# A change to a kernel

A Trainium2 kernel in raw Bass. Each change is traced through the code before it is run; then its result is given, and at the end why.

## The inputs

From the reference program:

~~~python
D_MODEL = 1024
BATCH = 1
SEQ = 512
DEPTH = 2
DEC_BATCH = 8
DEC_SEQ = 1
PAST_LEN = 4096
PAGE_SIZE = 128
GDN_HEADS = D_MODEL // 128
GDN_DK = 128
GDN_DV = 128
GDN_DIM = GDN_HEADS * GDN_DK
CONV_W = 4
GDN_CHUNK = 64
GDN_IN = 4 * GDN_DIM + 2 * GDN_HEADS
MLA_HEADS = D_MODEL // 128
Q_LORA = D_MODEL // 2
KV_LORA = D_MODEL // 4
NOPE_DIM = 128
ROPE_DIM = 64
QK_DIM = NOPE_DIM + ROPE_DIM
V_DIM = 128
MLA_IN = Q_LORA + KV_LORA + ROPE_DIM
ROPE_THETA = 10000.0
ATTN_BLOCK = 128
SOFTMAX_SCALE = QK_DIM ** -0.5
PEER_HEADS = 8
N_KEYS = 128
N_EXPERTS = N_KEYS * N_KEYS
PEER_TOPK = 16
PEER_QDIM = 256
PEER_HALF = PEER_QDIM // 2
PEER_BLOCK = 128
EPS = 1e-6
N_GDN = (DEPTH + 1) // 2
N_MLA = DEPTH // 2
kernel_name = 'hybrid_gdn_mla_peer_step'
~~~

The reference program's inputs, by name, type and shape:

~~~text
x_prompt: float32 [1, 512, 1024]
x_sample: float32 [8, 1, 1024]
cache_latent: float32 [1, 320, 128, 256]
cache_krope: float32 [1, 320, 128, 64]
cache_kscale: float32 [1, 320, 128, 8]
page_table: int32 [8, 32]
state_ssm: float32 [1, 8, 8, 128, 128]
state_conv: float32 [1, 8, 3, 3072]
norm_mix: float32 [2, 1024]
norm_ffn: float32 [2, 1024]
gdn_w_in: float32 [1, 1024, 4112]
gdn_conv_w: float32 [1, 4, 3072]
gdn_a_log: float32 [1, 8]
gdn_dt_bias: float32 [1, 8]
gdn_out_norm: float32 [1, 128]
gdn_w_out: float32 [1, 1024, 1024]
mla_w_in: float32 [1, 1024, 832]
mla_cq_norm: float32 [1, 512]
mla_ckv_norm: float32 [1, 256]
mla_w_uq: float32 [1, 512, 1536]
mla_q_norm: float32 [1, 192]
mla_k_norm: float32 [1, 192]
mla_w_uk: float32 [1, 256, 8, 128]
mla_w_uv: float32 [1, 256, 8, 128]
mla_w_out: float32 [1, 1024, 1024]
peer_w_q: float32 [2, 1024, 2048]
peer_sub_keys: float32 [2, 8, 2, 128, 128]
peer_u: float32 [2, 16384, 1024]
peer_v: float32 [2, 16384, 1024]
~~~

## The kernel

This version passes the check below. Parts that the changes do not touch are left out, as marked.

~~~python
from contextlib import ExitStack
import concourse.bass as bass
from concourse import mybir
ALU = mybir.AluOpType
ACT = mybir.ActivationFunctionType
AX = mybir.AxisListType
F32 = mybir.dt.float32
U32 = mybir.dt.uint32
ds = bass.ds
P = 128
D = 1024
KD = D // P
SEQ = 512
NT = SEQ // P
NS = 8
ROWS = SEQ + NS
H = 8
HD = 128
# ... lines 19 to 28 left out
TOPK = 16
# ... lines 30 to 33 left out
RING = 8
# ... lines 35 to 37 left out
def after(eng, *waits):
    for sem, value in waits:
        if not isinstance(value, int) or value > 0:
            eng.wait_ge(sem, value)
# ... lines 42 to 47 left out
apart = Apart()
class Core:
    def __init__(self, nc, ctx, ins, outs):
        self.nc, self.ctx, self.i, self.o = nc, ctx, ins, outs
        self.n = 0
        self.phase = 0
        apart.idle = nc.alloc_semaphore("idle")
        self.x = self.sbuf(ctx, "x", [P, NT, D])
        self.xs = self.sbuf(ctx, "xs", [NS, D])
# ... lines 57 to 60 left out
    def sbuf(self, ctx, name, shape, dtype=F32):
# ... lines 62 to 68 left out
        self.core, self.per = core, per
# ... lines 70 to 73 left out
    def at(self, name, i, k):
        return self.sems[name], i * self.per[name] + k
# ... lines 76 to 83 left out
def norm(core, gain, xn, xns, xnT):
    nc = core.nc
    T = NT + 1
    with Marks(core, "norm", gain=16, sum=T, root=T, inv=2 * T, row=T, turned=2 * T, copied=T, copied2=T) as s, ExitStack() as ctx:
        g = core.sbuf(ctx, "gain", [P, D])
        junk = core.sbuf(ctx, "junk", [P, D])
        stat = core.sbuf(ctx, "stat", [P, 3, NT + 1])
        bank = [core.psum(ctx, "turn", [P, 4, P]) for _ in range(4)]
        def normed(t):
            return xn[:, t, :] if t < NT else xns[:, :]
        with nc.Block() as block:
            @block.sync
            def _(sp):
                sp.dma_start(g[:, :], gain.to_broadcast([P, D])).then_inc(s["gain"], 16)
            @block.scalar
            def _(act):
                for t in range(NT + 3):
# ... lines 101 to 109 left out
                    if t >= 2:
                        n = rows_of(core, t - 2)[1]
                        act.wait_ge(s["turned"], 2 * (t - 2) + 1)
                        act.activation(xnT[:, 0:4, P * (t - 2):P * (t - 2) + n], bank[2 * (t % 2)][:, :, :n], ACT.Copy).then_inc(s["copied"], 1)
            @block.vector
            def _(dve):
                for t in range(NT + 2):
                    if t <= NT:
                        x, n = rows_of(core, t)
                        dve.wait_ge(s["sum"], t + 1)
                        dve.tensor_scalar(stat[:n, 1, t:t + 1], stat[:n, 0, t:t + 1], 1.0 / D, EPS, ALU.mult, ALU.add).then_inc(s["inv"], 1)
# ... lines 121 to 126 left out
                    if t:
                        n = rows_of(core, t - 1)[1]
                        dve.wait_ge(s["turned"], 2 * (t - 1) + 2)
                        dve.tensor_copy(xnT[:, 4:8, P * (t - 1):P * (t - 1) + n], bank[2 * ((t - 1) % 2) + 1][:, :, :n]).then_inc(s["copied2"], 1)
# ... lines 131 to 147 left out
def gdn_in(core, xnT, F, Fs, taps, ba):
    nc = core.nc
    W = 4
    NC, PAD = KINDS * H, CW - 1
    PART = ROWS // 2
    with Marks(core, "gdn", **{f"landed{w}": 16 for w in range(W)}, small=48, made=1, raw=1, sraw=1, kept=1, conved=1, silu=1,
               sconv=1, stored=32, bas=1, bac=2, zero=3) as s, ExitStack() as ctx:
        landed = [s[f"landed{w}"] for w in range(W)]
# ... lines 156 to 166 left out
        with nc.Block() as block:
            @block.sync
            def _(sp):
# ... lines 170 to 172 left out
                for c in range(W):
                    sp.dma_start(w[:, c, :, :], core.i["w_gdn"][c]).then_inc(landed[c], 16)
                with sp.Fori(1, NC // W) as i:
                    for c in range(W):
                        after(sp, (made, i * W + (c - W + 1)))
                        sp.dma_start(w[:, c, :, :], core.i["w_gdn"][ds(i * W + c, 1), :, :, :].rearrange("o p k n -> (o p) k n")).then_inc(landed[c], 16)
# ... lines 179 to 184 left out
            def _(pe):
                pe.wait_ge(small, 48)
                for t in range(NT + 1):
                    n = P if t < NT else NS
                    for k in range(KD):
                        last = pe.matmul(pba[:n, t, :], xnT[:, k, P * t:P * t + n], wba[:, k, :], start=k == 0, stop=k == KD - 1)
                last.then_inc(bas, 1)
                with pe.Fori(0, NC // W) as i:
                    for c in range(W):
                        after(pe, (landed[c], (i + 1) * 16), (raw, i * W + max(c - 1, 0)))
                        for k in range(KD):
                            for r in range(2):
                                last = pe.matmul(acc[c % 2][:, r, :], w[:, c, k, :], xnT[:, k, PART * r:PART * r + PART], start=k == 0, stop=k == KD - 1)
# ... lines 198 to 249 left out
def gdn_gate(core, ba, cols, srep, gout):
    nc = core.nc
    N = NT * H
    with Marks(core, "gate", inp=32, step=17, acts=6, summed=2) as s, ExitStack() as ctx:
# ... lines 254 to 325 left out
def gdn_norm(core, F, cols):
    nc = core.nc
    B = 4
    with Marks(core, "norms", square=1, summed=1, root=1, inv=2) as s, ExitStack() as ctx:
# ... lines 330 to 354 left out
def gdn_seq(core, F, cols, gout):
# ... lines 356 to 364 left out
    with Marks(core, "seq", rowed=8, staged=2, summed=2, diff=4, decay=4, masks=4, normed=6, signed=2,
# ... lines 366 to 368 left out
               gated=2) as s, ExitStack() as ctx:
# ... lines 370 to 377 left out
        S = two("S", (P, NT + 1, P))
        st = two("st", (P, 3, NT))
        pA, pB, pC, pD = ([core.psum(ctx, n, [P, NT, P]) for _ in range(2)] for n in ("pA", "pB", "pC", "pD"))
        at = s.at
        with nc.Block() as block:
# ... lines 383 to 404 left out
            def _(act):
                with act.Fori(0, H // 2) as i:
                    for a in range(2):
                        h = 2 * i + a
                        apart(act, at("turned", i, 0))
# ... lines 410 to 555 left out
def gdn_dec(core, Fs, srep, gout, os):
    nc = core.nc
    G, N = 4, H * NS
    with Marks(core, "dec", square=3, sums=2, root=2, prep=7, staged=4, landed0=16, landed1=16, u_made=2, tmp=6,
               o_made=2, o_out=2, stored=32, post=6) as s, ExitStack() as ctx:
        at = s.at
# ... lines 562 to 578 left out
        with nc.Block() as block:
            @block.sync
            def _(sp):
                def states(i, a):
                    sp.dma_start(S0[a][:, :, :], core.i["state_ssm"][ds((2 * i + a) * G, G), :, :].rearrange("j k v -> k j v")).then_inc(s[f"landed{a}"], 16)
# ... lines 584 to 596 left out
            def _(act):
# ... lines 598 to 601 left out
                with act.Fori(0, N // G // 2) as i:
                    for a in range(2):
                        apart(act, at("u_made", i, 0))
# ... lines 605 to 614 left out
            def _(pe):
# ... lines 616 to 618 left out
                with pe.Fori(0, N // G // 2) as i:
                    for a in range(2):
                        after(pe, (s[f"landed{a}"], i * 16 + 16), at("staged", i, 2 * a + 2), at("tmp", i, 0))
# ... lines 622 to 659 left out
def out_proj(core, rows, weight):
    nc = core.nc
    HALF = D // 2
    B = 4
    with Marks(core, "out", landed0=16, landed1=16, made=1, added=1) as s, ExitStack() as ctx:
        w = core.sbuf(ctx, "w", [P, KD, D])
        bank = [core.psum(ctx, "bank", [P, HALF]) for _ in range(B)]
        with nc.Block() as block:
            @block.sync
            def _(sp):
                for c in range(2):
                    sp.dma_start(w[:, :, HALF * c:HALF * c + HALF], weight.rearrange("(k p) n -> p k n", p=P)[:, :, HALF * c:HALF * c + HALF]).then_inc(s[f"landed{c}"], 16)
            @block.tensor
            def _(pe):
                for c in range(2):
                    pe.wait_ge(s[f"landed{c}"], 16)
# ... lines 676 to 692 left out
GRP_C = 4
# ... lines 694 to 712 left out
        self.pick = sb(ctx, "pick", [n, 2, TOPK])
        self.low = sb(ctx, "low", [n, 1])
        self.e = sb(ctx, "e", [n, TOPK])
        self.z = sb(ctx, "z", [n, 2])
def top_k(dve, s, name, v, k, scores, counting, index, half):
    n = k.n
    done = [TOP_HALF * half]
    def step(ins):
        ins.then_inc(s[name], 1)
        done[0] += 1
    def then(ins):
        step(ins)
        apart(dve, s.at(name, v, done[0]))
    def best(lots):
        for values, numbers, data, rest in lots:
            last = dve.max(values[:, 0:8], data)
            (then if data is lots[-1][2] else step)(last)
        for values, numbers, data, rest in lots:
            step(dve.max_index(numbers[:, 0:8], values[:, 0:8], data))
        for values, numbers, data, rest in lots:
            last = dve.match_replace(rest, values[:, 0:8], data, -3.0e38)
            (then if data is lots[-1][2] else step)(last)
        for values, numbers, data, rest in lots:
            last = dve.max(values[:, 8:16], rest)
            (then if data is lots[-1][2] else step)(last)
        for values, numbers, data, rest in lots:
            last = dve.max_index(numbers[:, 8:16], values[:, 8:16], rest)
            (then if data is lots[-1][2] else step)(last)
    def wide(col):
        return col.rearrange("p (a o) -> p a o", o=1).to_broadcast([n, TOPK, TOPK])
    if half == 0:
        best([(k.sv[:, p, :], k.si[:, p, :], scores[:n, p, :], k.rest[:, p, :]) for p in range(2)])
        assert done[0] == TOP_HALF, done[0]
        return
    step(dve.tensor_copy(k.sif[:, :, :], k.si[:, :, :]))
    then(dve.tensor_tensor(k.cand[:, :, :], wide(k.sv[:, 0, :]), k.sv[:, 1:2, :].to_broadcast([n, TOPK, TOPK]), ALU.add))
    best([(k.tv[:, :], k.ti[:, :], k.cand[:, :, :].rearrange("p a b -> p (a b)"), k.crest[:, :, :].rearrange("p a b -> p (a b)"))])
    step(dve.tensor_scalar(k.low[:, :], k.tv[:, 0:1], -1.0, None, ALU.mult))
    assert done[0] == TOP_LOW
    step(dve.tensor_scalar(k.tab[:, 0, :], k.ti[:, :], 4, None, ALU.logical_shift_right))
    then(dve.tensor_scalar(k.tab[:, 1, :], k.ti[:, :], TOPK - 1, None, ALU.bitwise_and))
    then(dve.tensor_copy(k.tabf[:, :, :], k.tab[:, :, :]))
    for p in range(2):
        last = dve.tensor_tensor(k.hit[:, p, :, :], wide(k.tabf[:, p, :]),
                                 counting[:n, :].rearrange("p (o b) -> p o b", o=1).to_broadcast([n, TOPK, TOPK]), ALU.is_equal)
        (then if p else step)(last)
    for p in range(2):
        last = dve.tensor_tensor(k.hit[:, p, :, :], k.hit[:, p, :, :], k.sif[:, p:p + 1, :].to_broadcast([n, TOPK, TOPK]), ALU.mult)
        (then if p else step)(last)
# ... lines 762 to 768 stand in the diff
    UNITS = NT * H
# ... lines 770 to 776 stand in the diff
        sk = core.sbuf(ctx, "sk", [P, 2 * H, NK])
        counting = core.sbuf(ctx, "counting", [P, TOPK])
        same = core.sbuf(ctx, "same", [P, NS, NS])
        ring = core.sbuf(ctx, "ring", [P, RING, 2 * D])
        k = TopK(core, ctx, P)
        idx = [core.sbuf(ctx, "idx", [P, TOPK], U32) for _ in range(2)]
        gate = core.sbuf(ctx, "gate", [P, TOPK])
        gated = [core.sbuf(ctx, "gated", [P, TOPK, P]) for _ in range(2)]
        hs = [core.sbuf(ctx, "hs", [P, TOPK]) for _ in range(2)]
        hg = [core.sbuf(ctx, "hg", [P, TOPK]) for _ in range(2)]
        diag = core.sbuf(ctx, "diag", [P, RING, P])
        ks = TopK(core, ctx, NS)
        sidx = core.sbuf(ctx, "sidx", [NS, H * TOPK])
        sgate = core.sbuf(ctx, "sgate", [NS, H * TOPK])
        sidxT = core.sbuf(ctx, "sidxT", [P, NS], U32)
        sgateT = core.sbuf(ctx, "sgateT", [P, NS])
        shs = core.sbuf(ctx, "shs", [P, 3, NS])
        sac = core.sbuf(ctx, "sac", [P, NS, NS])
        pS = core.psum(ctx, "pS", [P, 2, NK])
        pT = core.psum(ctx, "pT", [P, 2, NK])
        pq = core.psum(ctx, "pq", [P, SEQ])
        pqs = core.psum(ctx, "pqs", [P, NS])
        po = [core.psum(ctx, "po", [P, D]) for _ in range(2)]
        def turns(eng, head):
            head(0, True, False)
            with eng.Fori(1, H - 1) as h:
                head(h, False, False)
            head(H - 1, False, True)
        with nc.Block() as block:
            @block.sync
            def _(sp):
                for p in range(2):
                    sp.dma_start(w[:, p, :, :], weight[p]).then_inc(s[f"w{p}"], 16)
                sp.dma_start(sk[:, :, :], keys).then_inc(s["inp"], 16)
                sp.dma_start(counting[:, :], core.i["counting"]).then_inc(s["inp"], 16)
                sp.dma_start(same[:, :, :], core.i["same"]).then_inc(s["inp"], 16)
                with sp.Fori(1, H) as h:
                    for p in range(2):
                        after(sp, at("q_made", h - 1, p + 1))
# ... lines 816 to 836 stand in the diff
                    after(act, at("q_made", h, p + 1))
                    if not isinstance(h, int) or h:
                        after(act, at("scored", NT * h - 1, 1), at("sscored", h, 0))
                    act.activation(q[:, p, start:SEQ], pq[:, start:], ACT.Copy).then_inc(s["q_out"], 1)
                    act.activation(q[:, p, SEQ:], pqs[:, :], ACT.Copy).then_inc(s["q_out"], 1)
                def weigh(v):
                    after(act, at("top", v, TOP_LOW), at("gate", v, 0))
                    act.activation(k.e[:, :], k.tv[:, :], ACT.Exp, bias=k.low[:, 0:1], accum_out=k.z[:, 0:1]).then_inc(s["exped"], 1)
                for p in range(2):
                    after(act, (s["q_first"], p + 1))
                    act.activation(q[:, p, 0:P], po[p][:, 0:P], ACT.Copy).then_inc(s["first_out"], 1)
                for p in range(2):
                    queries(0, p, P)
                weigh(0)
                def head(h, first, last):
                    for t in range(NT):
                        u, a = NT * h + t, t % 2
                        if t == 2 and not last:
                            queries(h + 1, 0)
                        for g in range(GRPS):
                            after(act, at("dot", u, GRP_C * (g + 1)))
# ... lines 858 to 865 stand in the diff
                            if g == WEIGH_G and t == 2:
                                after(act, at("stop", h, TOP_LOW), at("sgate", h, 0))
                                act.activation(ks.e[:, :], ks.tv[:, :], ACT.Exp, bias=ks.low[:, 0:1], accum_out=ks.z[:, 0:1]).then_inc(s["sexped"], 1)
                        if t == 2 and not last:
                            queries(h + 1, 1)
                turns(act, head)
                act.wait_ge(s["sdot"], NS)
                act.activation(shs[:, 1, :], shs[:, 0, :], ACT.Gelu).then_inc(s["sgelu"], 1)
            @block.vector
            def _(dve):
                def weighed(v, b):
                    after(dve, at("exped", v, 1))
                    dve.reciprocal(k.z[:, 1:2], k.z[:, 0:1]).then_inc(s["gate"], 1)
                    after(dve, at("gate", v, 1))
                    dve.tensor_scalar(gate[:, :], k.e[:, :], k.z[:, 1:2], None, ALU.mult).then_inc(s["gate"], 1)
                    after(dve, at("gate", v, 2))
                    dve.tensor_tensor(gated[b][:, :, :], core.const[:, C_ID:C_ID + 1, :].to_broadcast([P, TOPK, P]),
                                      gate[:, :].rearrange("p (c o) -> p c o", o=1).to_broadcast([P, TOPK, P]), ALU.mult).then_inc(s["spread"], 1)
                def retrieve(v, b, half):
                    if half == 0:
                        apart(dve, at("scored", v, 1), at("exped", v, 0))
                    top_k(dve, s, "top", v, k, pS, counting, idx[b][:, :], half)
                dve.wait_ge(s["inp"], 48)
                retrieve(0, 0, 0)
                retrieve(0, 0, 1)
                weighed(0, 0)
                def add(u, t):
                    after(dve, at("pv", u, TOPK))
                    dve.tensor_tensor(core.x[:, t, :], po[t % 2][:, :], core.x[:, t, :], ALU.add).then_inc(s["added"], 1)
                def head(h, first, last):
                    for t in range(NT):
                        u, a = NT * h + t, t % 2
                        more = not (last and t == NT - 1)
                        for c in range(TOPK):
                            after(dve, at(f"landed{c % RING}", u, 16 * (c // RING + 1)))
                            dve.scalar_tensor_tensor(ring[:, c % RING, 0:D], ring[:, c % RING, 0:D], 1.0, xn[:, t, :],
                                                     ALU.mult, ALU.mult, accum_out=hs[a][:, c:c + 1]).then_inc(s["dot"], 1)
                            if c == 3 and not more:
                                dve.wait_ge(s["flip"], 1)
                                dve.tensor_copy(sidxT[:, :], pT[:, 0, 0:NS]).then_inc(s["flipped"], 1)
                                dve.tensor_copy(sgateT[:, :], pT[:, 1, 0:NS]).then_inc(s["flipped"], 1)
                            if c == 3 and more:
                                retrieve(u + 1, 1 - a, 0)
                            if c == 7 and more:
                                retrieve(u + 1, 1 - a, 1)
                            if c == 11:
                                if t or not first:
                                    add(u - 1, (t - 1) % NT)
                                if more:
                                    weighed(u + 1, 1 - a)
                            if c == 13 and t == 0:
                                apart(dve, at("sscored", h, 1), at("sexped", h, 0))
# ... lines 918 to 924 left out
                                dve.tensor_scalar(part(sgate, h, TOPK), ks.e[:, :], ks.z[:, 1:2], None, ALU.mult).then_inc(s["sgate"], 1)
                turns(dve, head)
                add(UNITS - 1, NT - 1)
                for b in range(NS):
                    dve.wait_ge(s["rowed"], b + 1)
                    dve.wait_ge(s[f"landed{b}"], 32 * UNITS + 16)
                    dve.scalar_tensor_tensor(ring[:, b, 0:D], ring[:, b, 0:D], 1.0, po[b % 2][:, :], ALU.mult, ALU.mult,
                                             accum_out=shs[:, 0, b:b + 1]).then_inc(s["sdot"], 1)
                dve.wait_ge(s["sgelu"], 1)
                dve.wait_ge(s["flipped"], 2)
                dve.tensor_tensor(shs[:, 2, :], shs[:, 1, :], sgateT[:, :], ALU.mult).then_inc(s["sact"], 1)
                dve.wait_ge(s["sact"], 1)
                dve.tensor_tensor(sac[:, :, :], same[:, :, :], shs[:, 2, :].rearrange("p (b o) -> p b o", o=1).to_broadcast([P, NS, NS]), ALU.mult).then_inc(s["sact"], 1)
                dve.wait_ge(s["spv"], 1)
                dve.tensor_tensor(core.xs[:, :], po[0][:NS, :], core.xs[:, :], ALU.add).then_inc(s["sadded"], 1)
            @block.tensor
            def _(pe):
                def queries(h, p, k0, k1, start=0):
                    if k0 == 0:
                        after(pe, at(f"w{p}", h, 16), at("q_out", h, 2 * p))
                    for j in range(k0, k1):
                        pe.matmul(pq[:, start:], w[:, p, j, :], xnT[:, j, start:SEQ], start=j == 0, stop=j == KD - 1)
                        last = pe.matmul(pqs[:, :], w[:, p, j, :], xnT[:, j, SEQ:ROWS], start=j == 0, stop=j == KD - 1)
                    if k1 == KD:
                        last.then_inc(s["q_made"], 1)
                def score(v, h, t):
                    after(pe, at("q_out", h, 4) if not isinstance(v, int) or v else (s["first_out"], 2), at("top", v, 0))
                    for p in range(2):
                        last = pe.matmul(pS[:, p, :], q[:, p, P * t:P * t + P], sk[:, :, :].rearrange("p s n -> p (s n)")[:, ds(h * (2 * NK) + p * NK, NK)], start=True, stop=True)
                    last.then_inc(s["scored"], 1)
                for p in range(2):
                    pe.wait_ge(s[f"w{p}"], 16)
                    for j in range(KD):
                        last = pe.matmul(po[p][:, 0:P], w[:, p, j, :], xnT[:, j, 0:P], start=j == 0, stop=j == KD - 1)
                    last.then_inc(s["q_first"], 1)
                pe.wait_ge(s["inp"], 48)
                score(0, 0, 0)
                for p in range(2):
                    queries(0, p, 0, KD, P)
                def head(h, first, last_head):
                    for t in range(NT):
                        u, a = NT * h + t, t % 2
                        if t < NT - 1:
                            score(u + 1, h, t + 1)
                        elif not last_head:
                            score(u + 1, h + 1, 0)
                        if t >= 2 or not first:
                            after(pe, at("added", u - 1, 0))
                        if last_head and t == NT - 1:
                            pe.wait_ge(s["sgate"], 2 * H)
# ... lines 975 to 981 stand in the diff
                            last.then_inc(s["pv"], 1)
                            if c == 1 and t == 0:
                                apart(pe, at("stop", h, 0))
                                for p in range(2):
                                    last = pe.matmul(pT[:NS, p, :], q[:, p, SEQ:], sk[:, :, :].rearrange("p s n -> p (s n)")[:, ds(h * (2 * NK) + p * NK, NK)], start=True, stop=True)
                                last.then_inc(s["sscored"], 1)
                            if t == 1 and c % 4 == 3 and not last_head:
                                queries(h + 1, 0, c // 2 - 1, c // 2 + 1)
                            if t == 2 and 3 <= c < 11 and not last_head:
                                queries(h + 1, 1, c - 3, c - 2)
                turns(pe, head)
                pe.wait_ge(s["added"], UNITS)
                for b in range(NS):
                    if b >= 2:
                        pe.wait_ge(s["sdot"], b - 1)
                    for e in range(2):
                        last = pe.matmul(po[b % 2][:, HALF * e:HALF * e + HALF], core.const[:NS, C_ID, b:b + 1].to_broadcast([NS, P]),
# ... lines 999 to 1004 stand in the diff
                last.then_inc(s["spv"], 1)
SCALE = QK ** -0.5
def turned_by(x, cos, sin, t1, t2, rope):
    def half(a, j):
        return a[:, :, j:j + 1, :]
    return [lambda dve: dve.tensor_tensor(t1, x, cos, ALU.mult),
            lambda dve: dve.tensor_tensor(half(t2, 0), half(x, 1), half(sin, 0), ALU.mult),
            lambda dve: dve.tensor_tensor(half(t2, 1), half(x, 0), half(sin, 1), ALU.mult),
            lambda dve: dve.tensor_tensor(rope, t1, t2, ALU.add)]
def mla_in(core, xnT, lat, kr, cqT, ckvT, krTs, cos, sin):
    nc = core.nc
    T = NT + 1
    HR = RD // 2
    with Marks(core, "min", w_q=16, w_k=16, gain=64, proj=1, square=2, mean=1, root=1, inv=1, normed=2, rope=4, turned=1, copied=3,
               stored=32) as s, ExitStack() as ctx:
        at = s.at
        w = core.sbuf(ctx, "w", [P, KD, MIN])
        gq = core.sbuf(ctx, "gq", [P, QL])
        gk = core.sbuf(ctx, "gk", [P, KL])
        junk = core.sbuf(ctx, "junk", [P, QL + KL])
        st = core.sbuf(ctx, "st", [P, T, 3, 2])
        cq = core.sbuf(ctx, "cq", [P, T, QL])
        t1 = core.sbuf(ctx, "t1", [P, T, RD])
        t2 = core.sbuf(ctx, "t2", [P, T, RD])
        pq = [core.psum(ctx, "pq", [P, QL]) for _ in range(2)]
        pk = [core.psum(ctx, "pk", [P, KL + RD]) for _ in range(2)]
        pt = core.psum(ctx, "pt", [P, 4, P])
        pu = core.psum(ctx, "pu", [P, 3, P])
        with nc.Block() as block:
            @block.sync
            def _(sp):
                wd = core.i["w_mla_in"].rearrange("(k p) n -> p k n", p=P)
                sp.dma_start(w[:, :, 0:QL], wd[:, :, 0:QL]).then_inc(s["w_q"], 16)
                sp.dma_start(w[:, :, QL:], wd[:, :, QL:]).then_inc(s["w_k"], 16)
                sp.dma_start(gq[:, :], core.i["g_cq"].to_broadcast([P, QL])).then_inc(s["gain"], 16)
                sp.dma_start(gk[:, :], core.i["g_ckv"].to_broadcast([P, KL])).then_inc(s["gain"], 16)
                sp.dma_start(cos[:, :, :], core.i["cos"]).then_inc(s["gain"], 16)
                sp.dma_start(sin[:, :, :], core.i["sin"]).then_inc(s["gain"], 16)
                sp.wait_ge(s["normed"], 2 * T)
                sp.wait_ge(s["rope"], 4 * T)
                for name, tile in (("lat", lat), ("kr", kr)):
                    sp.dma_start(core.o[name + "_p"].rearrange("(t p) r -> p t r", p=P), tile[:, 0:NT, :]).then_inc(s["stored"], 16)
                    sp.dma_start(core.o[name + "_s"], tile[:NS, NT, :]).then_inc(s["stored"], 16)
                sp.wait_ge(s["stored"], 64)
            @block.tensor
            def _(pe):
                pe.wait_ge(s["w_q"], 16)
                for t in range(T + 1):
                    if t < T:
# ... lines 1054 to 1056 left out
                        for k in range(KD):
                            pe.matmul(pq[t % 2][:n, :], xnT[:, k, P * t:P * t + n], w[:, k, 0:QL], start=k == 0, stop=k == KD - 1)
                        after(pe, (s["w_k"], 16))
                        for k in range(KD):
                            last = pe.matmul(pk[t % 2][:n, :], xnT[:, k, P * t:P * t + n], w[:, k, QL:], start=k == 0, stop=k == KD - 1)
# ... lines 1062 to 1115 left out
def mla_qkv(core, lat, kr, cqT, ckvT, cos, sin, q, kn, kr8, v, ksc, wuv):
# ... lines 1117 to 1119 left out
    with Marks(core, "qkv", w_k=16, w_v=16, w_q=16, gain=32, gains=1, q_made=1, q_out=1, k_made=1, v_made=1, v_out=1, k_square=2, q_square=1, rope=4, stat=11,
               root=2, k_out=3, q_done=2, stored=32) as s, ExitStack() as ctx:
        at = s.at
# ... lines 1123 to 1134 left out
        pv = core.psum(ctx, "pv", [P, H, HD])
        with nc.Block() as block:
# ... lines 1137 to 1148 left out
            def _(pe):
                for t in range(T):
# ... lines 1151 to 1156 left out
                    if t < NT:
                        after(pe, at("v_out", t, 0), (s["w_v"], 16))
                        project(pv[:, :, :].rearrange("p h d -> p (h d)"), 2, ckvT, wuv, H * HD).then_inc(s["v_made"], 1)
# ... lines 1160 to 1164 left out
            def _(act):
                for t in range(T):
                    n = P if t < NT else NS
                    if t < NT:
                        after(act, at("v_made", t, 1))
                        act.activation(v[:n, t, :, :], pv[:n, :, :], ACT.Copy).then_inc(s["v_out"], 1)
# ... lines 1171 to 1230 left out
def mla_seq(core, q, kn, kr8, v, oT):
    nc = core.nc
    with Marks(core, "att", q_staged=4, k_staged=6, q_turned=2, k_turned=2, q_copied=4, k_copied=4, scored=2 * NT, low=2 * NT, exped=2 * NT,
               inv=2 * NT, p_done=2 * NT, p_turned=2 * NT, p_even=NT, p_odd=NT, summed=2, out=2) as s, ExitStack() as ctx:
        at = s.at
# ... lines 1236 to 1246 left out
        with nc.Block() as block:
# ... lines 1248 to 1255 left out
            def _(act):
                with act.Fori(0, H // 2) as i:
                    for a in range(2):
                        apart(act, at("q_turned", i, 0))
# ... lines 1260 to 1275 left out
                    for a in range(2):
                        apart(act, at("summed", i, a + 1))
# ... lines 1278 to 1336 left out
def mla_dec(core, q, ckvT, krTs, ksc, wuv, os):
# ... lines 1338 to 1344 left out
    with Marks(core, "pag", inp=96, step=17, turned=1, lat_made=1, self_made=1,
               idx=2, lc0=16, lc1=16, lr0=16, lr1=16, lk0=16, lk1=16,
               flip=2 * NG, half0=2 * NG, half1=2 * NG, keyr=2 * NG, dotted=2 * NG, lined=2 * NG, staged=4, scored=2, soft0=10, soft1=10, maxed=2, spread=2, exped=4,
               pv=2, v_out=2, v_turned=2, o=6, final=1) as s, ExitStack() as ctx:
        at = s.at
# ... lines 1350 to 1353 left out
        idx = [core.sbuf(ctx, "idx", [P, 1], U32) for _ in range(2)]
# ... lines 1355 to 1370 left out
        S = [core.sbuf(ctx, "S", [P, PER, H]) for _ in range(2)]
# ... lines 1372 to 1391 left out
        with nc.Block() as block:
# ... lines 1393 to 1400 left out
            def _(pool):
                def gather(a, *lots):
                    for dst, src, name in lots:
                        pool.indirect_dma_start(out=flat(dst[a]), out_offset=None, in_=core.i[src],
                                                in_offset=bass.IndirectOffsetOnAxis(ap=idx[a][:, 0:1], axis=0)).then_inc(s[f"{name}{a}"], 16)
                latents, keys, factors = (c, "cache_latent", "lc"), (kr, "cache_krope", "lr"), (ks, "cache_kscale", "lk")
                for a in range(2):
                    pool.wait_ge(s["idx"], a + 1)
                    gather(a, latents, keys, factors)
                with pool.Fori(1, TURNS) as i:
                    for a in range(2):
                        apart(pool, at("idx", i, a + 1), at("flip", i - 1, NG * (a + 1)))
                        gather(a, keys)
                        apart(pool, at(f"soft{a}", i - 1, 1))
                        gather(a, factors)
                        apart(pool, at("pv", i - 1, a + 1))
                        gather(a, latents)
            @block.scalar
            def _(act):
# ... lines 1420 to 1423 left out
                def value_out(i, a):
                    after(act, at("pv", i, a + 1), at("v_turned", i, a))
                    act.activation(vs[:, :], pO[:, :], ACT.Copy).then_inc(s["v_out"], 1)
                def turn(i, first):
                    for a in range(2):
                        for g in range(NG):
# ... lines 1430 to 1432 left out
                            if a or not first:
# ... lines 1434 to 1441 left out
            def _(pe):
# ... lines 1443 to 1482 left out
                def step(i, a, g, first):
# ... lines 1484 to 1486 left out
                    if n or not first:
                        after(pe, at("half0", i, n - 1), at("half1", i, n - 1))
                    flips(i, a, g)
                    if n or not first:
# ... lines 1491 to 1494 left out
                    if n >= 2 or not first:
                        if g == 2 and (a or not first):
                            b = before(i, a)
                            apart(pe, at(f"soft{b[1]}", b[0], 1))
# ... lines 1499 to 1507 left out
                def values(i, a):
# ... lines 1509 to 1512 left out
                    last.then_inc(s["pv"], 1)
# ... lines 1514 to 1519 left out
                def turn(i, first):
                    for a in range(2):
                        for g in range(NG):
                            step(i, a, g, first)
                            if a or not first:
# ... lines 1525 to 1539 left out
            def _(dve):
# ... lines 1541 to 1545 left out
                def number(v, a):
                    dve.tensor_copy(idx[a][:, :], part(ptf, v, 1)).then_inc(s["idx"], 1)
# ... lines 1548 to 1584 left out
                def largest(i, a):
                    after(dve, at("scored", i, a + 1), (s[f"lk{a}"], i * 16 + 16), at("pv", i, 0))
# ... lines 1587 to 1614 left out
                def turn(i, first):
                    for a in range(2):
                        for g in range(NG):
                            after(dve, at("flip", i, NG * a + g + 1))
                            dve.tensor_copy(cT[g % 2][:, 1, :, :], b1[g % 2][:, :, :]).then_inc(s["half1"], 1)
                            if g or a or not first:
                                line(i, NG * a + g)
                            if a or not first:
                                {1: largest, 2: over_all, 3: lowered, 6: summed, 7: divided}.get(g, lambda i, a: None)(*before(i, a))
                            if g == 4:
                                apart(dve, at("dotted", i, NG * a + 1))
                                stage(2 * i + a + 1, 1 - a)
                                apart(dve, at(f"lc{a}", i, 16), at(f"lr{a}", i, 16), at(f"lk{a}", i, 16))
# ... lines 1628 to 1655 left out
def gdn_layer(core):
    with ExitStack() as ctx:
# ... lines 1658 to 1660 left out
        gout = core.sbuf(ctx, "gout", [P, 1])
        cols = core.sbuf(ctx, "cols", [P, 8, NT * H])
        srep = core.sbuf(ctx, "srep", [P, 3, H * NS])
        with ExitStack() as early:
            ba = core.sbuf(early, "ba", [P, NT + 1, 2 * H])
            taps = core.sbuf(early, "taps", [P, QKV, CW, NS])
            xnT = core.sbuf(early, "xnT", [P, KD, ROWS])
            with ExitStack() as rows:
                xn = core.sbuf(rows, "xn", [P, NT, D])
                xns = core.sbuf(rows, "xns", [NS, D])
                norm(core, core.i["norm_mix"][0:1, :], xn, xns, xnT)
            gdn_in(core, xnT, F, Fs, taps, ba)
            gdn_gate(core, ba, cols, srep, gout)
        gdn_dec(core, Fs, srep, gout, os)
        gdn_norm(core, F, cols)
        gdn_seq(core, F, cols, gout)
        out_proj(core, lambda k, t: F[:, k, P * t:P * t + P] if t < NT else os[:, k * NS:k * NS + NS], core.i["w_gdn_out"])
def mla_layer(core):
    with ExitStack() as ctx:
        oT = core.sbuf(ctx, "oT", [P, H, SEQ])
        os = core.sbuf(ctx, "os", [P, H * NS])
        ckvT = core.sbuf(ctx, "ckvT", [P, 2, ROWS])
        krTs = core.sbuf(ctx, "krTs", [RD, NS])
        ksc = core.sbuf(ctx, "ksc", [P, NT + 1, H])
        wuv = core.sbuf(ctx, "wuv", [P, 2, H * HD])
        q = core.sbuf(ctx, "q", [P, NT + 1, H, QK])
        with ExitStack() as keys:
            kn = core.sbuf(keys, "kn", [P, NT, H, HD])
            kr8 = core.sbuf(keys, "kr8", [P, NT, H, RD])
            v = core.sbuf(keys, "v", [P, NT, H, HD])
            with ExitStack() as early:
                lat = core.sbuf(early, "lat", [P, NT + 1, KL])
                kr = core.sbuf(early, "kr", [P, NT + 1, RD])
                cqT = core.sbuf(early, "cqT", [P, QL // P, ROWS])
                cos = core.sbuf(early, "cos", [P, NT + 1, RD])
                sin = core.sbuf(early, "sin", [P, NT + 1, RD])
                with ExitStack() as normed:
                    xnT = core.sbuf(normed, "xnT", [P, KD, ROWS])
                    with ExitStack() as rows:
                        xn = core.sbuf(rows, "xn", [P, NT, D])
                        xns = core.sbuf(rows, "xns", [NS, D])
                        norm(core, core.i["norm_mix"][1:2, :], xn, xns, xnT)
                    mla_in(core, xnT, lat, kr, cqT, ckvT, krTs, cos, sin)
                mla_qkv(core, lat, kr, cqT, ckvT, cos, sin, q, kn, kr8, v, ksc, wuv)
            mla_seq(core, q, kn, kr8, v, oT)
        mla_dec(core, q, ckvT, krTs, ksc, wuv, os)
        out_proj(core, lambda k, t: oT[:, k, P * t:P * t + P] if t < NT else os[:, k * NS:k * NS + NS], core.i["w_mla_out"])
def peer_layer(core, layer):
    with ExitStack() as ctx:
        xn = core.sbuf(ctx, "xn", [P, NT, D])
# ... lines 1711 to 1717 stand in the diff
        load(core)
        gdn_layer(core)
        peer_layer(core, 0)
        mla_layer(core)
        peer_layer(core, 1)
        store(core)
def host(x):
    import numpy as np
    def c(a):
        return np.ascontiguousarray(a)
    def slices(w):
        k, n = w.shape
        return c(w.reshape(k // P, P, n // P, P).transpose(2, 1, 0, 3))
    j, i = np.arange(P)[:, None], np.arange(P)[None, :]
    tiles = [i == j, j >= 0, i >= j, i > j, np.where(i <= j, 0.0, NEG)]
    tiles += [(i // (2 << l) == j // (2 << l)) & ((i >> l) % 2 == 1) & ((j >> l) % 2 == 0) for l in range(LEVELS)]
    w = np.asarray(x["gdn_w_in"])[0]
    where = np.concatenate([np.arange(SEQ).reshape(NT, P), np.full((1, P), PAST)]).T.astype(np.float32)
    freq = np.float32(ROPE_THETA) ** (-np.arange(RD // 2, dtype=np.float32) / np.float32(RD // 2))
    angle = where[:, :, None] * freq
    cos, sin = np.cos(angle), np.sin(angle)
    return {
        "const": c(np.stack([np.broadcast_to(t, (P, P)).astype(np.float32) for t in tiles], 1)),
        "x_prompt": c(x["x_prompt"][0]), "x_sample": c(x["x_sample"][:, 0]),
        "norm_mix": c(x["norm_mix"]), "norm_ffn": c(x["norm_ffn"]),
        "w_gdn": slices(w[:, :KINDS * H * P]), "w_ba": c(w[:, KINDS * H * P:].reshape(KD, P, 2 * H).transpose(1, 0, 2)),
        "conv_w": c(x["gdn_conv_w"][0].reshape(CW, QKV, P).transpose(2, 1, 0).reshape(P, QKV * CW)),
        "state_conv": c(x["state_conv"][0].reshape(NS, CW - 1, QKV, P).transpose(3, 2, 1, 0)),
        "dt_bias": c(x["gdn_dt_bias"]), "a_log": c(x["gdn_a_log"]), "g_out": c(x["gdn_out_norm"][0].reshape(P, 1)),
        "state_ssm": c(x["state_ssm"][0].transpose(1, 0, 2, 3).reshape(H * NS, P, P)),
        "w_gdn_out": c(x["gdn_w_out"][0]),
        "counting": c(np.broadcast_to(np.arange(TOPK, dtype=np.float32), (P, TOPK))),
        "same": c(np.broadcast_to(np.eye(NS, dtype=np.float32), (P, NS, NS))),
        "w_mla_in": c(x["mla_w_in"][0]), "g_cq": c(x["mla_cq_norm"]), "g_ckv": c(x["mla_ckv_norm"]),
        "cos": c(np.concatenate([cos, cos], 2)), "sin": c(np.concatenate([-sin, sin], 2)),
        "w_uk": c(x["mla_w_uk"][0].reshape(KL, H * HD)), "w_ukT": c(x["mla_w_uk"][0].transpose(2, 1, 0)),
        "w_uv": c(x["mla_w_uv"][0].reshape(KL, H * HD)), "w_uq": c(x["mla_w_uq"][0]),
        "g_q": c(x["mla_q_norm"]), "g_k": c(x["mla_k_norm"]), "w_mla_out": c(x["mla_w_out"][0]),
        "page_table": c(x["page_table"]), "rest": (np.arange(P) % GRP).astype(np.float32).reshape(P, 1),
        "cache_latent": c(x["cache_latent"][0].reshape(-1, PER * KL)), "cache_krope": c(x["cache_krope"][0].reshape(-1, PER * RD)),
# ... lines 1758 to 1764 stand in the diff
    "lat_p": (SEQ, KL), "kr_p": (SEQ, RD), "ksc_p": (SEQ, H), "lat_s": (NS, KL), "kr_s": (NS, RD), "ksc_s": (NS, H),
    "ssm_p": (H, P, P), "conv_p": (P, QKV, CW - 1), "ssm_s": (H * NS, P, P), "conv_s": (P, QKV, CW - 1, NS),
}
def kernel(**inputs):
    import numpy as np
    import concourse.bacc as bacc
    from concourse.bass_utils import run_bass_kernel_spmd
    nc = bacc.Bacc("TRN2", target_bir_lowering=False, num_devices=1)
    arrays = {f"in_{n}": a for n, a in host({n: np.asarray(a) for n, a in inputs.items()}).items()}
    ins = {n[3:]: nc.dram_tensor(n, a.shape, mybir.dt.from_np(a.dtype), kind="ExternalInput").ap() for n, a in arrays.items()}
    outs = {n: nc.dram_tensor(f"out_{n}", shape, F32, kind="ExternalOutput").ap() for n, shape in OUTS.items()}
    program(nc, ins, outs)
    result = run_bass_kernel_spmd(nc, [arrays], core_ids=[0]).results[0]
    o = {n: np.asarray(result[f"out_{n}"]) for n in OUTS}
    return (o["y_prompt"][None], o["y_sample"][:, None],
            o["lat_p"][None, None], o["kr_p"][None, None], o["ksc_p"][None, None],
            o["ssm_p"][None, None], o["conv_p"].transpose(2, 1, 0).reshape(1, 1, CW - 1, QKV * P),
            o["lat_s"][None, :, None], o["kr_s"][None, :, None], o["ksc_s"][None, :, None],
            o["ssm_s"].reshape(H, NS, P, P).transpose(1, 0, 2, 3)[None],
            o["conv_s"].transpose(3, 2, 1, 0).reshape(1, NS, CW - 1, QKV * P))
~~~

## The check

Each version is built for the chip and then run in the instruction-level simulator with its race detector on. The run must end, and the outputs must be finite and agree with the reference within bounds. A version can fail by a data race, a semaphore race, a deadlock, NaN or inf, wrong values, a read of memory that it has not written, or a refusal by the build. The simulator fills memory that was never written with NaN and refuses most reads of bytes that still belong to an earlier tile. The race detector takes semaphore waits and drains, with what follows from them, as order. Queue order serves between TensorE's matmuls and transposes, except in the row-tile case below; on another engine it does not order a compute instruction's write after an earlier compute instruction's read, whatever the distance. It also counts as data races, when nothing orders them, two engines on one PSUM bank and 32-partition quadrant, reads included; two matmuls from different row tiles of one tiling mode into one bank and quadrant; and two Pool instructions in which different Q7 cores both read or both write the same 16 partitions, the cores being counted from each operand's start partition. A wait on an engine's compute instruction covers its earlier compute instructions. Most reads of SBUF or PSUM bytes last written under another tensor's name are refused, padding included.

## Change 1, to the kernel above

~~~diff
--- before.py
+++ after.py
@@ -762,7 +762,7 @@
     then(dve.tensor_reduce(k.pick[:, :, :], k.hit[:, :, :, :], AX.X, ALU.add))
     step(dve.scalar_tensor_tensor(index, k.pick[:, 0, :], float(NK), k.pick[:, 1, :], ALU.mult, ALU.add))
     assert done[0] == TOP_STEPS, done[0]
-def peer(core, xn, xns, xnT, weight, keys, uv):
+def peer(core, xn, xns, xnT, weight, keys, tables):
     nc = core.nc
     HALF = D // 2
     GRPS = TOPK // GRP_C
@@ -770,7 +770,7 @@
     with Marks(core, "peer", inp=48, w0=16, w1=16, q_first=2, first_out=2, q_made=2, q_out=4, scored=1, top=TOP_STEPS, exped=1, gate=2, spread=1,
                dot=TOPK, gelu=GRPS, diag=TOPK, pv=TOPK, added=1, sscored=1, stop=TOP_STEPS, sexped=1, sgate=2, flip=1,
                flipped=2, rowed=1, sdot=1, sgelu=1, sact=2, spv=1, sadded=1,
-               **{f"landed{r}": 32 for r in range(RING)}) as s, ExitStack() as ctx:
+               **{f"{n}{r}": 32 for r in range(RING) for n in ("landed", "valued")}) as s, ExitStack() as ctx:
         at = s.at
         w = core.sbuf(ctx, "w", [P, 2, KD, P])
         q = core.sbuf(ctx, "q", [P, 2, ROWS])
@@ -816,21 +816,26 @@
                         sp.dma_start(w[:, p, :, :], weight[ds(2 * h + p, 1), :, :, :].rearrange("o p k n -> (o p) k n")).then_inc(s[f"w{p}"], 16)
             @block.gpsimd
             def _(pool):
+                def fetch(r, e, numbers):
+                    pool.indirect_dma_start(out=ring[:, r, D * e:D * e + D], out_offset=None, in_=tables[e],
+                                            in_offset=bass.IndirectOffsetOnAxis(ap=numbers, axis=0)).then_inc(s[f"{('landed', 'valued')[e]}{r}"], 16)
                 def head(h, first, last):
                     for t in range(NT):
                         u = NT * h + t
                         apart(pool, at("top", u, TOP_STEPS))
                         for c in range(TOPK):
                             if c >= RING or t or not first:
+                                apart(pool, at("dot", u, c - RING + 1))
+                            fetch(c % RING, 0, idx[t % 2][:, c:c + 1])
+                            if c >= RING or t or not first:
                                 apart(pool, at("pv", u, c - RING + 1))
-                            pool.indirect_dma_start(out=ring[:, c % RING, :], out_offset=None, in_=uv,
-                                                    in_offset=bass.IndirectOffsetOnAxis(ap=idx[t % 2][:, c:c + 1], axis=0)).then_inc(s[f"landed{c % RING}"], 16)
+                            fetch(c % RING, 1, idx[t % 2][:, c:c + 1])
                 turns(pool, head)
                 pool.wait_ge(s["flipped"], 2)
                 for j in range(NS):
                     pool.wait_ge(s["pv"], UNITS * TOPK - RING + j + 1)
-                    pool.indirect_dma_start(out=ring[:, j, :], out_offset=None, in_=uv,
-                                            in_offset=bass.IndirectOffsetOnAxis(ap=sidxT[:, j:j + 1], axis=0)).then_inc(s[f"landed{j}"], 16)
+                    for e in range(2):
+                        fetch(j, e, sidxT[:, j:j + 1])
             @block.scalar
             def _(act):
                 def queries(h, p, start=0):
@@ -858,8 +863,8 @@
                             act.activation(hg[a][:, GRP_C * g:GRP_C * g + GRP_C], hs[a][:, GRP_C * g:GRP_C * g + GRP_C], ACT.Gelu).then_inc(s["gelu"], 1)
                             after(act, at("gelu", u, g + 1), at("spread", u, 1))
                             for c in range(GRP_C * g, GRP_C * g + GRP_C):
-                                if c == RING or c == 0:
-                                    after(act, at("pv", u, c - RING + GRP_C) if c or t or not first else (s["pv"], 0))
+                                if c % GRP_C == 0 and (c >= RING or t or not first):
+                                    after(act, at("pv", u, c - RING + GRP_C))
                                 act.activation(diag[:, c % RING, :], gated[a][:, c, :], ACT.Copy, scale=hg[a][:, c:c + 1]).then_inc(s["diag"], 1)
                             if g == WEIGH_G and not (last and t == NT - 1):
                                 weigh(u + 1)
@@ -975,7 +980,7 @@
                             pe.transpose(pT[:, 0, 0:NS], sidx[:, :], core.const[:NS, C_ID, 0:NS])
                             pe.transpose(pT[:, 1, 0:NS], sgate[:, :], core.const[:NS, C_ID, 0:NS]).then_inc(s["flip"], 1)
                         for c in range(TOPK):
-                            after(pe, at("diag", u, c + 1))
+                            after(pe, at("diag", u, c + 1), at(f"valued{c % RING}", u, 16 * (c // RING + 1)))
                             for e in range(2):
                                 last = pe.matmul(po[a][:, HALF * e:HALF * e + HALF], diag[:, c % RING, :], ring[:, c % RING, D + HALF * e:D + HALF * e + HALF],
                                                  start=c == 0, stop=c == TOPK - 1)
@@ -999,6 +1004,8 @@
                                          xns[:, HALF * e:HALF * e + HALF], start=True, stop=True)
                     last.then_inc(s["rowed"], 1)
                 pe.wait_ge(s["sact"], 2)
+                for b in range(NS):
+                    pe.wait_ge(s[f"valued{b}"], 32 * UNITS + 16)
                 for e in range(2):
                     for b in range(NS):
                         last = pe.matmul(po[0][:NS, HALF * e:HALF * e + HALF], sac[:, b, :], ring[:, b, D + HALF * e:D + HALF * e + HALF], start=b == 0, stop=b == NS - 1)
@@ -1711,7 +1718,7 @@
         xns = core.sbuf(ctx, "xns", [NS, D])
         xnT = core.sbuf(ctx, "xnT", [P, KD, ROWS])
         norm(core, core.i["norm_ffn"][layer:layer + 1, :], xn, xns, xnT)
-        peer(core, xn, xns, xnT, core.i[f"w_peer{layer}"], core.i[f"keys{layer}"], core.i[f"uv{layer}"])
+        peer(core, xn, xns, xnT, core.i[f"w_peer{layer}"], core.i[f"keys{layer}"], (core.i[f"u{layer}"], core.i[f"v{layer}"]))
 def program(nc, ins, outs):
     with ExitStack() as ctx:
         core = Core(nc, ctx, ins, outs)
@@ -1758,7 +1765,7 @@
         "cache_kscale": c(x["cache_kscale"][0].reshape(-1, PER * H)),
         **{f"w_peer{l}": slices(x["peer_w_q"][l]) for l in range(2)},
         **{f"keys{l}": c(x["peer_sub_keys"][l].reshape(2 * H, NK, P).transpose(2, 0, 1)) for l in range(2)},
-        **{f"uv{l}": np.concatenate([x["peer_u"][l], x["peer_v"][l]], 1) for l in range(2)},
+        **{f"{n}{l}": c(x[f"peer_{n}"][l]) for n in "uv" for l in range(2)},
     }
 OUTS = {
     "y_prompt": (SEQ, D), "y_sample": (NS, D),
~~~

### Trace

1. The hunks, in order:
   - The `peer` signature takes `tables`, a pair, instead of `uv`.
   - `Marks` gains `valued0..7`, 32 per unit each, beside `landed0..7`.
   - Pool splits one 2*D row fetch into U (`ring[:, r, 0:D]`, `landed`, gated by `dot`) and V (`ring[:, r, D:2*D]`, `valued`, gated by `pv`). The eight sample fetches are split too.
   - ACT waits on `pv` at each group of four instead of at c = 0 and 8.
   - PE waits on `valued` before each pv pair, and on all eight before the sample product.
   - The `peer_layer` call and `host` pass `u{l}` and `v{l}` as separate DRAM tensors.

2. Operands. `np.concatenate([u, v], 1)` fed rows of 2*D into `ring[:, r, :]`, and the halves were used as D and D, so each table has rows of D = 1024 floats. `fetch` writes a [P, D] slice, contiguous 4096 bytes per partition, with one index per partition. The names `u0`, `v0`, `u1`, `v1` collide with no printed key. `ring` keeps its size, so SBUF does not grow. Indirect DMA stays on Pool, where the Trainium skill ("DMA: Bandwidth & Descriptors") places it.

3. Semaphore numbers. `peer` had 29 names plus 8; it now has 45. The NeuronCore has 256, of which some are reserved. How `Marks` allocates and frees is left out, so nothing is concluded beyond a modest increase. The largest value is 32*32+16 = 1040 for `valued`, the same as `landed` already reached.

4. U half of a slot. At unit 0, c = 8, Pool waits `dot` >= 1, so dot 0 has both read and rewritten `ring[:, 0, 0:D]`. At unit 1, c = 0 it waits 16-7 = 9, so dot 8 is done. At unit 31, c = 15 it waits 496+8 = 504, which is dot 7 of that unit. DVE waits `landed` at 32u+16 or 32u+32, and the next increment on that semaphore is issued only after that dot. No two U fetches on one semaphore are in flight together, so the skill's warning on sharing a DMA semaphore does not bite.

5. V half. V fetch c waits `pv` >= 16u+c-7, the completion of the product that last read the slot. PE waits `valued` at 32u+16*(c//8+1): for u = 0, 16 at c = 0 and 32 at c = 8; for u = 5, c = 9, 192. The fetch that takes it past 32u+16 waits for the pv that itself waited for 32u+16. Each wait has one set of increments that can meet it.

6. Is `idx` overwritten while a V fetch still reads it? `landed` for U(u, c) no longer covers V(u, c). In unit u, DVE writes `idx[(u+1)%2]` in the retrieve at c == 7. Its previous readers are unit u-1's fetches, the last being V(u-1, 15). `landed` for U(u, 7) shows that Pool passed V(u, 6), whose wait is pv >= 16u-1. The half 0 retrieve at c == 3 waits `at("scored", v, 1)` with v = u+1. PE issues `score(u+1, ...)` after all unit u-1 products, the last of which followed the wait on `valued7` for V(u-1, 15). That wait closes the hazard, including across head boundaries. At unit 0 the target `idx[1]` has no readers.

7. `diag` slots. Formerly the `dot` wait implied old `pv` values through the fetch; it now implies less. ACT waits `at("pv", u, c - RING + GRP_C)` = 16u+c-4 before writing slots c..c+3 modulo 8. Their last users are c-8..c-5.
   - Unit 0, c = 8: pv >= 4, products 0..3 done.
   - Unit 1, c = 0: pv >= 12, products 8..11 done.
   - Unit 1, c = 4: pv >= 16, products 12..15 done. This wait was absent before and is now needed.
   - Unit 0, c = 0 and 4 skip the wait and have no earlier user.

8. `hg[a]` and `hs[a]`, reused every second unit; queue order on ACT does not order a write after an earlier read. The gelu of unit u, group 0 waits dot(u, 4). That needs U(u, 3), issued after Pool's V(u, 2) wait pv >= 16u-5, so pv(u-1, 10) is complete and PE had seen `diag` 11 of unit u-1. Every diag read of unit u-2 precedes that. For `hs`, DVE's dot(u, 0) follows U(u, 0), which follows V(u-1, 15) and its wait pv >= 16(u-1)+8, so diags and gelus of unit u-2 are finished. Both close with almost a unit to spare.

9. `gated[1-a]` is written by DVE at c == 11 for u+1 and was last read by ACT's diags in unit u-1. `weighed` waits `exped` for u+1, which ACT issues during unit u, after those reads. `gate` has the same link: ACT waited `spread` of unit u before the later `exped`. The TopK tiles and `pS` rest on `scored`, `top`, `exped` and `gate`, which are unchanged.

10. PSUM. `po[a]` at unit u still waits `added` >= u-1, so add(u-2) has left the bank; add(u-1) reads the other tile after `pv` 16u. The early query use of `po` is closed by `first_out` 2 before score 0. No new reader of PSUM appears, and `pT` keeps its stop/sgate/flip waits.

11. Can the split create a cycle? Pool may block on pv c-8 before V(c). That product needs its diag, whose group needs dots at most up to c-5; those U rows were already issued. It needs V(c-8), also issued. The diag at c needs pv c-5 from PE, which needs earlier diags and values. The retrieve at c == 3 of unit u waits for PE to finish unit u-1, which needs V(u-1, 15); Pool issued it before U(u, 0), which DVE has already consumed. At c == 11, `exped` for u+1 needs the top steps from c == 7 and ACT work up to WEIGH_G; that constant is left out, but the ACT waits before it now reach at most pv values backed by already issued V fetches for groups 0 to 2. No cycle appears.

12. Sample tail. Pool waits pv >= 512-8+j+1 = 505+j, so product 8+j of unit 31 is done; that product followed its diag, gelu and dot, hence the U half of slot j is free too. `fetch(j, e, sidxT[:, j:j+1])` follows `flipped` >= 2. `landed{j}` and `valued{j}` each reach 1040. DVE waits the former before its in-place product on U; PE waits all eight of the latter before `ring[:, b, D...]`. Thus every final increment is also waited for before the phase ends. `sac` is covered by `sact` 2.

13. Values. U row times `xn` gives hs, V rows enter the product with diag, and both use the same indices and the same order of accumulation, so the arithmetic is unchanged.

14. Weighing. No fault is found in the printed lines. The riskiest new access is V(u-1, 15) reading `idx` beside DVE's rewrite in unit u, closed by `at("scored", v, 1)` through PE's `valued` wait; the `diag` reuse at c = 4 and 12 is closed by the widened group wait. What remains uncertain is semaphore allocation in left-out `Marks` lines. The forecast is a pass.

Verdict before the run: it passes the check (chance of passing: 88 in 100).

### Result

The version passed the check. It also gave the right result on a Trainium2 chip.

## Why change 1 passed

A near version failed with a data race:

~~~text
RaceCondition: Single-core race (core 0)
WRITE(diag_160) without proper synchronization with prior op READ(diag_160) which is PE instruction #1987, but this WRITE is only synchronized with PE instructions through #1985.
Prior Instruction I-6984 :  PE Matmult out=[dt.float32@po_186_set+512:[[1024, 128], [1, 512]]] in=[dt.float32@ring_135_set+15872:[[16384, 128], [1, 512]], dt.float32@diag_160_set+896:[[1024, 128], [1, 128]]] start_tensor_calc=False stop_tensor_calc=False tile_size=(128, 128) tile_position=(0, 0)  update:S[peer_pv_9]++1
[cut]
~~~

From that version to this one:

~~~diff
--- before.py
+++ after.py
@@ -864,6 +864,6 @@
                             after(act, at("gelu", u, g + 1), at("spread", u, 1))
                             for c in range(GRP_C * g, GRP_C * g + GRP_C):
-                                if c == RING or c == 0:
-                                    after(act, at("pv", u, c - RING + GRP_C) if c or t or not first else (s["pv"], 0))
+                                if c % GRP_C == 0 and (c >= RING or t or not first):
+                                    after(act, at("pv", u, c - RING + GRP_C))
                                 act.activation(diag[:, c % RING, :], gated[a][:, c, :], ACT.Copy, scale=hg[a][:, c:c + 1]).then_inc(s["diag"], 1)
                             if g == WEIGH_G and not (last and t == NT - 1):
~~~

The easiest place to break is `diag`, eight slots that ACT rewrites and PE reads. Before the split, one fetch filled both halves of a ring slot after `pv` 16u+c-7, so ACT's wait on `dot` also proved that the old product of that slot had finished. After it, U row c follows only V fetch c-1, whose wait is `pv` 16u+c-8, one product short.

At c = 4 to 7 the gelu waits 16u+8 dots. Through Pool that reaches U(u, 7), hence V(u, 6) and `pv` 16u-1, which misses product 15 of unit u-1. DVE closes that gap: before dots 5 to 8 it has waited at c == 3 for `scored` of u+1 (for `flip` in the last unit), which PE issues after every product of unit u-1. At c = 12 to 15 the gelu's chain gives 16u+7, and no such wait reaches product 7 of unit u, the last reader of slot 7, so it stays open.

The near version waited only at `if c == RING or c == 0`. Its message fits exactly: `diag_160_set+896` is slot 7 (7*128), `ring_135_set+15872` is slot 7's V half (14336+1024+512), and order reaches #1985 where #1987 is needed, one product of two matmuls short. The read is product 7, not 15: slot 7 has only these two users, and product 15 would carry `stop_tensor_calc=True`. The write is therefore the one at c = 15, in the last group.

Now `c % GRP_C == 0` waits `pv` 16u+c-4 at every group except the first two of unit 0, covering the last users c-8 to c-5. The deciding rule comes from the code's counts and the message: ACT's write needs a wait reaching PE's last read. `idx` is held by PE's `valued` wait before `score`.

The trace in hindsight. The forecast was right. Step 7 rightly saw that `dot` now implies less and that the widened wait covers each group's old users. But it is false that the wait at unit 1, c = 4 is "now needed": DVE's wait on `scored` of u+1 already orders product 15 of unit u-1 before dots 5 to 8, the very link that step 6 used for `idx`. The wait that was needed is the one at c = 12, which step 7 does not list and step 14 names only beside c = 4.
Step 8 is false in "Both close with almost a unit to spare": for `hs` the chain proves `pv` 16(u-1)+8, that is 8 of 16 products beyond unit u-2, half a unit; for `hg` it proves 11. The ordering itself holds.
Steps 3 and 11 leaned on left-out lines, the semaphore allocation in `Marks` and the value of `WEIGH_G`. The simulator pass settles both doubts for this build; the chip run gave the right result.

To carry over. When one fetch is split into two with separate gates, recount every buffer whose reuse was ordered only through the old joint gate, down to the last slot of each group, since the new chain may stop one product short.
